# Staging buffers shared by the up-projection and down-projection phases, with the first down-projection reads issued early

A Trainium2 kernel in Tile, reviewed for correctness before it was run.

## The reference

~~~python
import jax, jax.numpy as jnp
from jax import lax
import numpy as np
D_MODEL = 1024
BATCH = 1
SEQ = 2048
DEPTH = 1
HEAD_DIM = 64
N_HEADS_FOX = D_MODEL // (2 * HEAD_DIM)
N_HEADS_SB = D_MODEL // (2 * HEAD_DIM)
D_FOX = N_HEADS_FOX * HEAD_DIM
D_SB = N_HEADS_SB * HEAD_DIM
D_MIX = D_FOX + D_SB
N_IN = 3 * D_FOX + 3 * D_SB + N_HEADS_FOX
BLOCK_Q = 128
D_FF = int(round(8 * D_MODEL / 3 / 64)) * 64
CONV_WIDTH = 3
N_MOD = 6
EPS = 1e-6
kernel_name = 'hybrid_fox_stickbreaking_convffn_adaln'
def rms_norm(x, g):
    xf = x.astype(jnp.float32)
    y = xf * lax.rsqrt(jnp.mean(xf * xf, axis=-1, keepdims=True) + EPS)
    return (y * g.astype(jnp.float32)).astype(x.dtype)
def split_heads(t, n_heads):
    B, S, _ = t.shape
    return t.reshape(B, S, n_heads, HEAD_DIM).transpose(0, 2, 1, 3)
def head_rms_norm(o, g):
    B, H, S, Dh = o.shape
    o = o.transpose(0, 2, 1, 3)
    return rms_norm(o, g.reshape(H, Dh)).reshape(B, S, H * Dh)
def to_blocks(t):
    B, H, S = t.shape[:3]
    nb = S // BLOCK_Q
    t = t.reshape((B, H, nb, BLOCK_Q) + t.shape[3:])
    return jnp.moveaxis(t, 2, 0)
def from_blocks(t):
    nb, B, H, bq, Dh = t.shape
    return jnp.moveaxis(t, 0, 2).reshape(B, H, nb * bq, Dh)
def forgetting_attention(q, k, v, log_f):
    S = q.shape[2]
    scale = HEAD_DIM ** -0.5
    F = jnp.cumsum(log_f.astype(jnp.float32), axis=-1)
    kpos = jnp.arange(S)
    nb = S // BLOCK_Q
    def one_block(args):
        i, q_blk, F_blk = args
        qpos = i * BLOCK_Q + jnp.arange(BLOCK_Q)
        s = jnp.einsum('bhqd,bhkd->bhqk', q_blk, k, preferred_element_type=jnp.float32) * scale
        s = s + F_blk[..., None] - F[:, :, None, :]
        causal = kpos[None, :] <= qpos[:, None]
        s = jnp.where(causal, s, -jnp.inf)
        p = jax.nn.softmax(s, axis=-1)
        return jnp.einsum('bhqk,bhkd->bhqd', p.astype(v.dtype), v)
    out = lax.map(one_block, (jnp.arange(nb), to_blocks(q), to_blocks(F)))
    return from_blocks(out)
def stick_breaking_attention(q, k, v):
    S = q.shape[2]
    scale = HEAD_DIM ** -0.5
    kpos = jnp.arange(S)
    nb = S // BLOCK_Q
    def one_block(args):
        i, q_blk = args
        qpos = i * BLOCK_Q + jnp.arange(BLOCK_Q)
        z = jnp.einsum('bhqd,bhkd->bhqk', q_blk, k, preferred_element_type=jnp.float32) * scale
        strict = kpos[None, :] < qpos[:, None]
        log_one_minus_beta = jnp.where(strict, jax.nn.log_sigmoid(-z), 0.0)
        rest = lax.cumsum(log_one_minus_beta, axis=3, reverse=True) - log_one_minus_beta
        log_a = jax.nn.log_sigmoid(z) + rest
        a = jnp.where(strict, jnp.exp(log_a), 0.0)
        return jnp.einsum('bhqk,bhkd->bhqd', a.astype(v.dtype), v)
    out = lax.map(one_block, (jnp.arange(nb), to_blocks(q)))
    return from_blocks(out)
def causal_depthwise_conv(u, w, b):
    C = u.shape[-1]
    y = lax.conv_general_dilated(
        u, w.astype(u.dtype).reshape(CONV_WIDTH, 1, C),
        window_strides=(1,), padding=[(CONV_WIDTH - 1, 0)],
        dimension_numbers=('NWC', 'WIO', 'NWC'), feature_group_count=C)
    return y + b.astype(u.dtype)
def setup_inputs(seed: int = 0) -> dict:
    key = jax.random.key(seed)
    ks = jax.random.split(key, 16)
    L, D = DEPTH, D_MODEL
    f32 = jnp.float32
    def nrm(k, shape, s):
        return jax.random.normal(k, shape, f32) * s
    return {
        'x': nrm(ks[0], (BATCH, SEQ, D), 1.0),
        'c': nrm(ks[1], (BATCH, D), 1.0),
        'w_ada': nrm(ks[2], (L, D, N_MOD * D), D ** -0.5),
        'b_ada': nrm(ks[3], (L, N_MOD * D), 0.02),
        'g_attn': 1.0 + nrm(ks[4], (L, D), 0.02),
        'w_in': nrm(ks[5], (L, D, N_IN), D ** -0.5),
        'b_fgate': 2.0 + nrm(ks[6], (L, N_HEADS_FOX), 0.5),
        'g_out_fox': 1.0 + nrm(ks[7], (L, D_FOX), 0.02),
        'g_out_sb': 1.0 + nrm(ks[8], (L, D_SB), 0.02),
        'w_out': nrm(ks[9], (L, D_MIX, D), D_MIX ** -0.5),
        'g_mlp': 1.0 + nrm(ks[10], (L, D), 0.02),
        'w_up': nrm(ks[11], (L, D, 2 * D_FF), D ** -0.5),
        'conv_w': nrm(ks[12], (L, CONV_WIDTH, 2 * D_FF), CONV_WIDTH ** -0.5),
        'conv_b': nrm(ks[13], (L, 2 * D_FF), 0.02),
        'w_down': nrm(ks[14], (L, D_FF, D), D_FF ** -0.5),
        'g_final': 1.0 + nrm(ks[15], (D,), 0.02),
    }
def reference(x, c, w_ada, b_ada, g_attn, w_in, b_fgate, g_out_fox, g_out_sb, w_out,
              g_mlp, w_up, conv_w, conv_b, w_down, g_final):
    sizes = [D_FOX, D_FOX, D_FOX, D_SB, D_SB, D_SB]
    offsets = np.cumsum(sizes).tolist()
    for l in range(DEPTH):
        mod = jax.nn.silu(c) @ w_ada[l] + b_ada[l]
        shift_a, scale_a, gate_a, shift_m, scale_m, gate_m = [
            m[:, None, :] for m in jnp.split(mod, N_MOD, axis=-1)]
        h = rms_norm(x, g_attn[l]) * (1.0 + scale_a) + shift_a
        proj = h @ w_in[l]
        q_f, k_f, v_f, q_s, k_s, v_s, f_logit = jnp.split(proj, offsets, axis=-1)
        log_f = jax.nn.log_sigmoid((f_logit + b_fgate[l]).astype(jnp.float32))
        o_fox = forgetting_attention(split_heads(q_f, N_HEADS_FOX), split_heads(k_f, N_HEADS_FOX),
                                     split_heads(v_f, N_HEADS_FOX), log_f.transpose(0, 2, 1))
        o_sb = stick_breaking_attention(split_heads(q_s, N_HEADS_SB), split_heads(k_s, N_HEADS_SB),
                                        split_heads(v_s, N_HEADS_SB))
        mix = jnp.concatenate([head_rms_norm(o_fox, g_out_fox[l]),
                               head_rms_norm(o_sb, g_out_sb[l])], axis=-1)
        x = x + gate_a * (mix @ w_out[l])
        h = rms_norm(x, g_mlp[l]) * (1.0 + scale_m) + shift_m
        u = causal_depthwise_conv(h @ w_up[l], conv_w[l], conv_b[l])
        u_gate, u_val = jnp.split(u, 2, axis=-1)
        x = x + gate_m * ((jax.nn.silu(u_gate) * u_val) @ w_down[l])
    return rms_norm(x, g_final)
_drawn_inputs = setup_inputs
def setup_inputs(seed=0):
    import zlib
    import numpy as np
    out = dict(_drawn_inputs(seed))
    spreads = {}
    factors = {'g_attn': 4.805,
     'g_out_fox': 7.924,
     'g_out_sb': 7.462,
     'g_mlp': 4.529,
     'conv_b': 5.551,
     'g_final': 2.85}
    for name, (base, spread) in spreads.items():
        noise = np.random.default_rng([zlib.crc32(name.encode()), seed]).standard_normal(out[name].shape)
        drawn = base * np.exp(spread * noise) if base else spread * noise
        out[name] = __import__('jax').numpy.asarray(drawn.astype(out[name].dtype))
    for name, factor in factors.items():
        out[name] = (out[name] * factor).astype(out[name].dtype)
    return out
~~~

## The kernel before

This version passed the check below.

Parts that the change does not touch are left out, as marked.

~~~python
from contextlib import ExitStack
import concourse.bass as bass
import concourse.tile as tile
from concourse import mybir
from concourse._compat import with_exitstack
from concourse.masks import make_identity
F32 = mybir.dt.float32
F32R = mybir.dt.float32r
BF16 = mybir.dt.bfloat16
AF = mybir.ActivationFunctionType
ALU = mybir.AluOpType
PSUM = bass.MemoryType.PSUM
DRAM = bass.MemoryType.DRAM
P = 128
S = 2048
D = 1024
KT = D // P
HD = 64
NH = 8
NPAIR = 8
TB = 512
NTB = S // TB
DFF = 2752
NFULL = DFF // P
REST = DFF - NFULL * P
EPS = 1e-6
BIG = 1e30
@with_exitstack
def kernel_body(ctx: ExitStack, tc: tile.TileContext, x, c, w_ada, b_ada, g_attn, w_in, b_fgate,
                      g_out_fox, g_out_sb, w_out, g_mlp, w_up, conv_w, conv_b, w_down, g_final, out):
    nc = tc.nc
    x, out = x[0], out[0]
    w_ada, w_in, w_out, w_up, conv_w, w_down = w_ada[0], w_in[0], w_out[0], w_up[0], conv_w[0], w_down[0]
    def f(t):
        return t.bitcast(F32)
# ... lines 36 to 38 left out
    const = ctx.enter_context(tc.tile_pool(name="const", bufs=1))
    dram = ctx.enter_context(tc.tile_pool(name="dram", bufs=1, space=DRAM))
    hs = [[dram.tile([P, 2, TB], F32, name=f"hs{t}_{k}") for k in range(KT)] for t in range(NTB)]
    os_ = [[dram.tile([P, TB], F32, name=f"os{p}_{t}") for t in range(NTB)] for p in range(NPAIR)]
    hms = [[dram.tile([P, 2 * TB], F32, name=f"hm{s}_{k}") for k in range(KT)] for s in range(2)]
    gs = [[dram.tile([P if k < NFULL else REST, 2 * TB], F32, name=f"g{k}_{s}") for s in range(2)]
          for k in range(NFULL + 1)]
    wos = [dram.tile([P, 2, D], F32, name=f"wos{k}") for k in range(KT)]
    x1s = [dram.tile([P, D], F32, name=f"x1s{t}") for t in range(S // P)]
    vs = {k: [[dram.tile([P, 4, 2, P], F32, name=f"vs_{k}{p}_{t}") for t in range(NTB)] for p in range(2)]
          for k in ("sb", "fox")}
    zs = [dram.tile([4 * NH, P], F32, name=f"zs{t}") for t in range(NTB)]
    log_f = dram.tile([NTB * NH, TB], F32, name="log_f")
    fs = dram.tile([NH, S], F32, name="fs")
    rstd = [dram.tile([2 * NPAIR, TB], F32, name=f"rstd{t}") for t in range(NTB)]
    gate_m = dram.tile([P, D], F32, name="gate_m")
    edge = const.tile([P, TB + 1], F32, name="edge")
# ... lines 56 to 58 left out
    ones = const.tile([P, P], F32, name="ones")
    nc.vector.memset(ones, 1.0)
    headsel = const.tile([P, 2], F32, name="headsel")
# ... lines 62 to 64 left out
    var = [const.tile([P, 4, 2 * NPAIR], F32, name=f"var{t}") for t in range(NTB)]
    epsc = const.tile([P, 1], F32, name="epsc")
    nc.vector.memset(epsc, EPS)
    cols = const.tile([P, P + 96], F32, name="cols")
    conv = const.tile([P, 4, 2 * NFULL + 1], F32, name="conv")
    cs = const.tile([P, KT], F32, name="cs")
    mod_a = const.tile([P, 2, KT], F32, name="mod_a")
    mod_m = const.tile([P, 2, KT], F32, name="mod_m")
    bf_c = const.tile([4 * NH, 1], F32, name="bf_c")
    R_GA, R_GM, R_GF, R_GS, R_BA = 0, 8, 16, 20, 24
    def rms_scale(pool, xts, tag, junk=None):
        n = len(xts)
        ss = pool.tile([P, n], F32, name=f"ss_{tag}", bufs=4)
        if junk is None:
            junk = pool.tile([P, D], BF16, name=f"junk_{tag}", bufs=1)
# ... lines 80 to 84 left out
    def modulate(pool, pst, xts, mod, dest, done, tag, lo_engine=None, affine_dve=False, junk=None, prepare=None):
# ... lines 86 to 93 left out
        for kt in range(KT):
# ... lines 95 to 99 left out
            hf = pool.tile([P, n], F32, name=f"hf_{tag}", bufs=2)
# ... lines 101 to 116 left out
    def open_pool(name, side=None, space=None):
        st = pools[name] = ExitStack()
        kw = dict(space=space) if space is not None else {}
        return st.enter_context(tc.tile_pool(name=name, bufs=1, side=side, reuse_waits="tile", **kw))
    def close_pool(*names):
        for name in names:
            pools.pop(name).close()
    psb = open_pool("psb", space=PSUM)
    psa = open_pool("psa", side="right", space=PSUM)
    sl_ = open_pool("sl")
    sb = open_pool("sb", side="right")
    px = open_pool("px", side="right")
    sm = open_pool("mod", side="right")
    def bank(pool, tag, bufs):
        return pool.tile([P, 512], F32, name=f"ps_{tag}", tag=tag, bufs=bufs)
# ... lines 132 to 135 left out
    def load_x(tb):
        xts = [px.tile([P, D], F32, name="xt", tag="xt", bufs=4) for _ in range(TB // P)]
# ... lines 138 to 140 left out
    def h_tile():
        return sl_.tile([P, 2, TB], F32R, name="hp", bufs=10)
    def wide():
        return f(h_tile()).rearrange("p a n -> p (a n)")
    crow = sm.tile([KT, P], F32, name="crow")
# ... lines 146 to 149 left out
    NR = R_BA + 6 * KT
    rows = sm.tile([NR, P], F32, name="rows")
# ... lines 152 to 160 left out
    gba = sm.tile([P, KT], F32, name="gba")
    nc.vector.scalar_tensor_tensor(gba, cols[:, R_BA + KT:R_BA + 2 * KT], 1.0, cols[:, R_GA:R_GA + KT], ALU.add, ALU.mult)
    def mod_cols(kt):
        w = sm.tile([P, KT, 2, P], F32, name="ada", bufs=3)
# ... lines 165 to 167 left out
        t = sm.tile([P, 2, P], F32, name="adas", bufs=2)
# ... lines 169 to 183 left out
    wfr = sm.tile([P, KT, NH], F32, name="wfr")
# ... lines 185 to 187 left out
    def forget_sums():
        z = sx.tile([NTB * NH, TB], F32, name="fz", tag="a", bufs=7)
        e = sx.tile([NTB * NH, TB], F32, name="fe", tag="a", bufs=7)
# ... lines 191 to 199 left out
        for t in range(NTB):
            e = sx.tile([NH, TB], F32, name="fl", tag="a", bufs=7)
            z = sx.tile([NH, TB], F32, name="fc", tag="a", bufs=7)
            nc.sync.dma_start(e, log_f[t * NH:(t + 1) * NH])
            nc.vector.tensor_tensor_scan(z, e, e, carry, ALU.add, ALU.bypass)
            carry = sx.tile([NH, 1], F32, name="carry", bufs=2)
            nc.vector.tensor_copy(carry, z[:, TB - 1:TB])
            nc.sync.dma_start(fs[:, t * TB:(t + 1) * TB], z)
    def load_w(kind, p):
        base = (0 if kind == "fox" else 3 * 512) + p * P
        lo_engine = nc.vector if (kind, p) == ("sb", 0) else None
        def load(tag, kt, first, step):
            raw = sl_.tile([P, 2, P], F32, name=f"raw_{tag}", tag="wraw", bufs=3)
# ... lines 213 to 215 left out
            w_ = sl_.tile([P, 2, n], F32R, name=f"w_{tag}", bufs=8)
# ... lines 217 to 234 left out
    def finish_proj(kind, p, tb, aq, w, hts, res, ak=None):
        i = units.index((kind, p, tb))
        more = 3 < i < 16
        Q = ex.tile([P, 2, 2, TB], F32R, name="Q") if more and i % 3 == 2 else sb.tile([P, 2, 2, TB], F32R, name="Q", bufs=2)
        K = ex.tile([P, 2, TB], F32R, name="K") if i in (5, 13) else sb.tile([P, 2, TB], F32R, name="K", bufs=5)
        V = sb.tile([P, 4, 2, P], F32R, name="V", bufs=6)
        q2 = sl_.tile([P, 2, TB], F32R, name="q2", bufs=2)
        k2 = sl_.tile([P, 2, TB], F32R, name="q2", bufs=2)
# ... lines 243 to 261 left out
        else:
            V1 = (ex.tile([P, 4, 2, P], F32R, name="V") if (kind, p) == ("sb", 2) else
                  sb.tile([P, 4, 2, P], F32R, name="V", bufs=6))
            forget = (kind, p) == ("sb", 0)
            step, width = (1, 2 * P + NH) if forget else (2, 2 * P)
            if forget:
                zn = px.tile([P, 4, NH], F32, name="zn", bufs=1)
# ... lines 269 to 285 left out
            if forget:
                b = pt()
                nc.tensor.transpose(b[0:4 * NH, 0:P], zn.rearrange("p t n -> p (t n)"), ident)
                zt = px.tile([4 * NH, P], F32, name="zt", bufs=1)
# ... lines 290 to 305 left out
    def norm_proj(tb, xts, w, res):
# ... lines 307 to 320 left out
        yield from modulate(px, pt, xts, mod_a, lambda kt: h_tile(), done, "a", nc.vector if tb == 0 else None, tb > 0,
                            f(sb.tile([P, 2, 2 * 2 * P], F32R, name="at", bufs=3)).rearrange("p a n -> p (a n)"),
# ... lines 323 to 329 left out
    class Group:
        def __init__(self, head, kts, blk, first, last, diag):
            self.head, self.kts, self.blk, self.first, self.last, self.diag = head, kts, blk, first, last, diag
        def turn(self):
            b = pt()
            self.at = at = sb.tile([P, 2, 2 * 2 * P], F32R, name="at", bufs=3)
# ... lines 336 to 355 left out
    class Head:
# ... lines 357 to 366 left out
        def finish(self):
            o, oT, hl, j2 = self.o, self.unit.oT, self.hl, self.j2
            o2 = sb.tile([HD, 2 * P], F32, name="o2", bufs=2)
# ... lines 370 to 375 left out
    class SbItem:
# ... lines 377 to 387 left out
        def weights(self, qi):
# ... lines 389 to 392 left out
            if last:
                head.right = getattr(head, "right", [None, None])
                if long_rows:
                    head.right[qi] = sx.tile([P, S + 1], F32, name="rw", bufs=3)
            if long_rows:
                r = head.right[qi][:, ch * 512:ch * 512 + need + 1]
            else:
                r = sx.tile([P, 512 + 1], F32, name="r", bufs=7)
            self.at[qi] = a = sx.tile([P, 512], F32, name="a", bufs=7)
# ... lines 402 to 410 left out
            else:
                nc.gpsimd.tensor_copy(r[:, need:need + 1], head.right[qi][:, 0:1])
                rev = r[:, 0:need + 1][:, ::-1]
                nc.vector.tensor_tensor_scan(rev, rev, rev, 1.0, ALU.mult, ALU.bypass)
            nc.gpsimd.tensor_mul(a[:, :need], a[:, :need], r[:, 1:need + 1])
            if not long_rows:
                head.right[qi] = r
    class FoxItem:
        def __init__(self, head):
# ... lines 420 to 426 left out
        def weights(self, qi, ch):
            head, n = self.head, self.head.n
            W = (2 * head.j + qi + 1) * P
            Fb = Fbs[head.unit.p][head.hl]
            ls = head.unit.ls
            if ch == 0:
                self.mn = None
                if n > 2:
                    self.rows[qi] = sx.tile([P, S], F32, name="p", bufs=4)
                elif qi == 0:
                    both = sx.tile([P, S], F32, name="p", bufs=4)
# ... lines 438 to 442 left out
            if ch == n - 1:
                diag = sx.tile([P, P], F32, name="Fd", bufs=3)
# ... lines 445 to 447 left out
            for lo, hi, add in cuts:
                m2 = sx.tile([P, 1], F32, name="mn", bufs=8)
# ... lines 450 to 457 left out
    def tick(n=1):
        for d in deferred:
            d[1] -= n
        while deferred and deferred[0][1] <= 0:
            deferred.pop(0)[0]()
    class Unit:
        def __init__(self, index):
# ... lines 465 to 468 left out
        def enter(self):
            enter_unit(self)
            self.res = results[self.kind, self.p]
            self.oT = sb.tile([P, TB], F32, name="oT", bufs=2)
            if self.kind == "fox":
                self.ls = sx.tile([P, 2, 4], F32, name="ls", bufs=2)
# ... lines 475 to 484 left out
        def head_var(self, j2):
            sq = sx.tile([P, 2 * P], F32, name="sq", bufs=1)
# ... lines 487 to 501 left out
    def attend(unit_list, behind, reach):
# ... lines 503 to 512 left out
        def forward(n):
            for parts in room():
                while parts and n > 0:
                    parts.pop(0)()
                    n -= 1
        room()
        while queue:
            unit, item, parts = queue[0]
            while parts:
                parts.pop(0)()
            owed = sum(len(parts) for parts in room())
            spread = max(1, -(-2 * len(item.groups) // 3))
            for gi, g in enumerate(item.groups):
                g.turn()
                forward(-(-owed * (gi + 1) // spread) - (owed - sum(len(parts) for parts in room())))
                if len(waiting) >= behind:
                    waiting.pop(0).add()
                waiting.append(g)
                tick()
                yield unit
            queue.pop(0)
            room()
        while waiting:
            waiting.pop(0).add()
            yield unit
    def fold_out(gt):
        for kt in range(KT):
            raw = wide()
            nc.sync.dma_start(raw, w_out[kt * P:(kt + 1) * P, :])
            for n in range(2):
                sl = slice(n * TB, (n + 1) * TB)
                nc.vector.scalar_tensor_tensor(raw[:, sl], raw[:, sl], cols[:, R_GF + kt:R_GF + kt + 1], gt[:, sl],
                                               ALU.mult, ALU.mult)
                w = h_tile()
# ... lines 547 to 549 left out
    def late_mod():
        cr = f(h_tile())[0:2 * NFULL + 1].rearrange("p a (b n) -> p (a b) n", b=4)[:, 0:4]
        for k in range(4):
            src = conv_w[k] if k < 3 else conv_b[0]
            for i in range(2):
                base = i * DFF
                nc.sync.dma_start(cr[i * NFULL:(i + 1) * NFULL, k],
                                  src[base:base + NFULL * P].rearrange("(t p) -> t p", p=P))
                nc.sync.dma_start(cr[2 * NFULL:2 * NFULL + 1, k, i * REST:(i + 1) * REST],
                                  src[base + NFULL * P:base + DFF].rearrange("(t p) -> t p", t=1))
        b = pt()
        for k in range(4):
            nc.tensor.transpose(b[:, k * P:k * P + 2 * NFULL + 1], cr[:, k], ident[:2 * NFULL + 1, :2 * NFULL + 1])
        nc.vector.tensor_copy(conv, b.rearrange("p (k n) -> p k n", k=4)[:, :, 0:2 * NFULL + 1])
        yield
        late = ((2, 0), (5, 1), (3, None), (4, None))
        for part, gate in late:
            wsum = wide()
            for kt in range(KT):
                w = wide()
                nc.sync.dma_start(w, w_ada[kt * P:(kt + 1) * P, part * D:(part + 1) * D])
                for n in range(0, D, 512):
# ... lines 572 to 578 left out
            if gate is not None:
                gt = wide()
                nc.sync.dma_start(gt, b_ada[0:1, part * D:(part + 1) * D].to_broadcast([P, D]))
                for n in range(2):
                    b = pt()
                    nc.tensor.matmul(b, ones, wsum[:, n * 512:(n + 1) * 512], start=True, stop=True)
                    nc.vector.tensor_add(gt[:, n * 512:(n + 1) * 512], b, gt[:, n * 512:(n + 1) * 512])
                    yield
                if gate == 0:
                    yield from fold_out(gt)
                else:
                    nc.sync.dma_start(gate_m, gt)
            else:
                cb = pt()
# ... lines 593 to 610 left out
    HT = 2 * P
    def head_scale(tb, b, pool):
# ... lines 613 to 616 left out
        r = pool.tile([8 * NPAIR, P], F32, name="rs", bufs=1)
# ... lines 618 to 620 left out
    def load_o(u, p):
        o = p2a.tile([P, HT], F32, name="o", bufs=3)
        nc.sync.dma_start(o, os_[p][u // 2][:, (u % 2) * HT:(u % 2 + 1) * HT])
        return o
    def make_mix(u, mix, pool, loaded=()):
        for p in range(NPAIR):
            o = loaded.pop(0) if loaded else load_o(u, p)
            r = p2a.tile([P, HT], F32, name="r", bufs=3)
            for h in range(2):
# ... lines 630 to 633 left out
            m = pool.tile([P, 2, HT], F32R, name="mix", bufs=8)
            split(m[:, 0], m[:, 1], o, nc.vector)
            mix.append(m)
            yield
    def out_proj(u, mix, x1_tile, acc_bank, xts):
        for t in range(2):
            row = u * HT + t * P
            xt = x1_tile()
            nc.sync.dma_start(xt, x[row:row + P, :])
            for n in range(2):
                b = acc_bank()
                for p in range(NPAIR):
                    for i, (a, bb) in enumerate(((0, 0), (0, 1), (1, 0))):
                        nc.tensor.matmul(b, mix[p][:, a, t * P:(t + 1) * P], wo[p][:, bb, n * 512:(n + 1) * 512],
                                         start=p == 0 and i == 0, stop=p == NPAIR - 1 and i == 2)
                    if p % 2:
                        yield
                nc.vector.tensor_add(xt[:, n * 512:(n + 1) * 512], b, xt[:, n * 512:(n + 1) * 512])
            nc.sync.dma_start(x1s[row // P], xt)
            xts.append(xt)
        yield
    mix0 = []
    def first_mix(loaded):
        mix = mix0
        for kt, _ in enumerate(make_mix(0, mix, p2a, loaded)):
            w = p2a.tile([P, 2, D], F32R, name=f"wo{kt}")
            nc.sync.dma_start(f(w), wos[kt])
            wo.append(w)
            yield
    def first_out():
        pair = sx.tile([P, S], F32, name="p", bufs=4)
        halves = [pair[:, :D], pair[:, D:]]
        yield from out_proj(0, mix0, lambda: halves.pop(0), lambda: bank(psc, "bc", 2), [])
    Fbs = {}
    tail = None
    lm = late_mod()
    plan = [Unit(i) for i in range(len(units))]
    made = [0]
    def fill_proj(target, limit=len(units)):
        while stock and made[0] < limit and taken[0] < target:
            if next(stock[0], StopIteration) is StopIteration:
                stock.pop(0)
                made[0] += 1
                continue
            taken[0] += 1
    def enter_unit(u):
        nonlocal tail, psc, p2a
        while made[0] <= u.index:
            taken_before = taken[0]
            fill_proj(taken_before + 1)
        if u.kind == "fox" and u.tb == 0:
            Fbs[u.p] = [[sx.tile([P, TB], F32, name="Fb", bufs=8) for _ in range(NTB)] for _ in range(2)]
            for t in range(NTB):
                for h in range(2):
                    nc.sync.dma_start(Fbs[u.p][h][t],
                                      fs[2 * u.p + h:2 * u.p + h + 1, t * TB:(t + 1) * TB].to_broadcast([P, TB]))
        if u.index >= len(units) - 2:
            head_scale(u.index - len(units) + 2, pt(), sx)
        if u.index == len(units) - 1:
            drain(lm)
            close_pool("sl", "psa")
            psc = open_pool("psc", side="right", space=PSUM)
            p2a = open_pool("p2a")
            tail = first_mix([load_o(0, p) for p in range(3)])
    def steps_of(i):
        return 0 if i >= len(units) else 18 if units[i][1] % 2 == 0 else 10
    def unit_proj(i):
        yield from proj_gen(units[i], xt0 if i == 0 else None)
    psc = p2a = ex = None
    wo = []
    stock = [unit_proj(i) for i in range(len(units))]
    taken = [0]
    long_rows = False
    while not made[0]:
        fill_proj(taken[0] + 1)
    close_pool("mod")
    sx = open_pool("sx", side="right")
    for u in plan[:3]:
        first = taken[0]
        for k, _ in enumerate(attend([u], 2, 1)):
            fill_proj(first + (k + 1) * 24 // u.count, u.index + 2)
        while made[0] <= u.index + 1:
            fill_proj(taken[0] + 1)
    tick(1 << 20)
    close_pool("sx", "px")
    ex = open_pool("ex", side="right")
    sx = open_pool("sx", side="right")
    long_rows = True
    base = taken[0]
    goal = 0
    seen = {}
    def amount(p):
        return sum(steps_of(i) for i in ((4, 5) if p == 0 else range(4 * p + 2, 4 * p + (5 if p == 3 else 6))))
    total = {p: sum(plan[4 * p + t].count for t in ((3,) if p == 0 else range(4))) for p in range(4)}
    for u in attend(plan[3:16], 2, 2):
        seen[u.p] = seen.get(u.p, 0) + 1
        if u.index == 4 and u.p == 1 and seen[1] == 1:
            forget_sums()
        fill_proj(base + sum(amount(p) for p in range(u.p)) + amount(u.p) * min(1, seen[u.p] / total[u.p]))
    tick(1 << 20)
    while made[0] <= 16:
        fill_proj(taken[0] + 1)
    close_pool("sx", "ex")
    ex = None
    sx = open_pool("fx", side="right")
    base = taken[0]
    seen = {}
    late = {}
    for u in attend(plan[16:], 2, 2):
        seen[u.index] = seen.get(u.index, 0) + 1
        share = seen[u.index] / u.count
        fill_proj(base + sum(steps_of(i) for i in range(17, u.index + 1)) + steps_of(u.index + 1) * min(1, share / 0.8))
        if tail is not None:
            next(tail, None)
        elif u.index > 16:
            while late.get(u.index, 0) < min(4, 4 * share):
                late[u.index] = late.get(u.index, 0) + 1
                next(lm, None)
    drain(tail)
    drain(first_out())
    tick(1 << 20)
    for t in range(2, NTB):
        head_scale(t, bank(psc, "bc", 2), p2a)
    close_pool("fx", "sb", "psb")
    psd = open_pool("psd", space=PSUM)
    ho = open_pool("hop0", side="right")
    wp = open_pool("wup", side="right")
    p2b = open_pool("p2b")
    NU = S // HT
    def finish_out(u, xts):
        sl = slice(u % 4 * HT, (u % 4 + 1) * HT)
        r = rms_scale(p2b, xts, "m")
        for i, xt in enumerate(xts):
            nc.vector.tensor_scalar_mul(xt, xt, r[:, i:i + 1])
        for kt in range(KT):
            ps = bank(psd, "t", 2)
            for i, xt in enumerate(xts):
                nc.tensor.transpose(ps[:, i * P:(i + 1) * P], xt[:, kt * P:(kt + 1) * P], ident)
            hf = p2b.tile([P, HT], F32, name="hf_m", bufs=2)
            nc.scalar.activation(hf, ps[:, :HT], AF.Identity, scale=mod_m[:, 0, kt:kt + 1],
                                 bias=mod_m[:, 1, kt:kt + 1])
            nc.scalar.dma_start(hms[u // 4][kt][:, sl], hf)
    def x1_tile():
        return p2b.tile([P, D], F32, name="x1", bufs=4)
    mixes = {}
    for u in range(NU):
        if u + 1 < NU:
            mixes[u + 1] = []
            drain(make_mix(u + 1, mixes[u + 1], p2b if u % 2 == 0 else p2a))
        xts = []
        if u:
            drain(out_proj(u, mixes[u], x1_tile, lambda: bank(psd, "o", 4), xts))
        else:
            for t in range(2):
                xts.append(x1_tile())
                nc.sync.dma_start(xts[t], x1s[t])
        finish_out(u, xts)
    close_pool("p2b", "p2a")
    ho1 = open_pool("hop1")
    up_ = open_pool("up")
    NK = KT // 2
    SB = 2 * TB
    def bank_a():
        return bank(psd, "o", 4)
    def bank_c():
        return bank(psd, "t", 2)
    obs = {}
    def h_operands(sblk, j):
        pool = ho if j == 0 else ho1
        xh = ho.tile([P, 2, SB], F32, name="xh", bufs=2)
        for i in range(2):
            nc.sync.dma_start(xh[:, i], hms[sblk][j + i * NK])
        b = pool.tile([P, 3, 2, TB], F32R, name=f"ob{j}")
        a = pool.tile([P, 4, 2, TB], F32R, name=f"oa{j}")
        tt = ho.tile([P, 2, TB], F32, name="tt", bufs=1)
        t4 = wp.tile([P, TB], F32, name="t4", tag="ws", bufs=3)
        b11, b12 = xh[:, 0, 0:TB], xh[:, 0, TB:SB]
        b21, b22 = xh[:, 1, 0:TB], xh[:, 1, TB:SB]
        def put(hi, lo, s):
            split(hi, lo, s, nc.vector)
        nc.gpsimd.tensor_sub(tt[:, 0], b22, b12)
        nc.gpsimd.tensor_sub(b12, b12, b11)
        nc.vector.tensor_sub(tt[:, 1], b22, b12)
        nc.vector.tensor_sub(t4, b21, tt[:, 1])
        put(b[:, 0:2, 0], b[:, 0:2, 1], tt)
        put(b[:, 2, 0], b[:, 2, 1], t4)
        put(a[:, 0, 0], a[:, 0, 1], b11)
        put(a[:, 1:3, 0], a[:, 1:3, 1], xh[:, 1].rearrange("p (a n) -> p a n", n=TB))
        put(a[:, 3, 0], a[:, 3, 1], b12)
        return [a[:, 0], b[:, 1], a[:, 1], a[:, 3], b[:, 0], a[:, 2], b[:, 2]], a
    def load_up(col_sets):
        raw = wp.tile([P, KT, P], F32, name="wuraw", bufs=3)
        at = 0
        for col, n in col_sets:
            nc.sync.dma_start(raw[:, :, at:at + n], w_up[:, col:col + n].rearrange("(k p) n -> p k n", p=P))
            at += n
        return raw
    def w_split(s):
        w = wp.tile([P, 2, NK, P], F32R, name="wu", bufs=7)
        split(w[:, 0], w[:, 1], s, nc.vector)
        return w
    def w_operands(ci):
        g, v = load_up([(ci * P, P)]), load_up([(DFF + ci * P, P)])
        a11, a12, a21, a22 = g[:, 0:NK], g[:, NK:KT], v[:, 0:NK], v[:, NK:KT]
        s3 = wp.tile([P, NK, P], F32, name="ws", tag="ws", bufs=3)
        s2 = wp.tile([P, NK, P], F32, name="ws", tag="ws", bufs=3)
        nc.gpsimd.tensor_sub(s3, a11, a21)
        nc.gpsimd.tensor_add(a21, a21, a22)
        nc.gpsimd.tensor_sub(s2, a21, a11)
        yield w_split(a11)
        yield w_split(s2)
        yield w_split(a12)
        nc.gpsimd.tensor_sub(a12, a12, s2)
        yield w_split(a21)
        yield w_split(s3)
        yield w_split(a12)
        yield w_split(a22)
    def product(b, w, o, j, first, last):
        for i, (p, q) in enumerate(((0, 0), (0, 1), (1, 0))):
            nc.tensor.matmul(b, w[:, p, j], o[:, q], start=first and i == 0, stop=last and i == 2,
                             skip_group_check=True)
    def snap():
        return up_.tile([P, TB], F32, name="snap", bufs=4)
    def y_tile():
        return up_.tile([P, SB + 2], F32, name="y", bufs=3)
    T0, T1 = slice(2, TB + 2), slice(TB + 2, SB + 2)
    def pair_first(ws, yg, yv):
        banks = [bank(psd, "o", 4), bank(psd, "o", 4), bank(psd, "o", 4), bank(psd, "o", 4),
                 bank(psd, "t", 2), bank(psd, "t", 2), bank(psc, "bc", 2)]
        for j in range(NK):
            for s in (1, 4, 6, 0, 2, 5, 3):
                product(banks[s], ws[s], obs[j][0][s], j, j == 0, j == NK - 1)
        b1, b6, b2, b5, b7, b3, b4 = banks
        p1, t, u3 = snap(), snap(), snap()
        nc.scalar.activation(p1, b1, AF.Copy)
        nc.vector.tensor_add(t, b6, p1)
        nc.vector.tensor_add(yg[:, T0], b2, p1)
        nc.vector.tensor_add(u3, b7, t)
        nc.vector.tensor_add(t, b5, t)
        nc.vector.tensor_add(yv[:, T1], b5, u3)
        nc.vector.tensor_add(yg[:, T1], b3, t)
        nc.vector.tensor_add(yv[:, T0], b4, u3)
    def pair(ws, nxt, yg, yv):
        def run(b, s, first):
            for j in range(NK):
                product(b, ws[s], obs[j][0][s], j, first and j == 0, j == NK - 1)
            if nxt is not None:
                later.append(next(nxt))
        later = []
        a = bank_a()
        run(a, 0, True)
        p1 = snap()
        nc.scalar.activation(p1, a, AF.Copy)
        b = bank_a()
        run(b, 1, True)
        t, w = snap(), snap()
        nc.vector.tensor_add(t, b, p1)
        run(a, 2, False)
        nc.scalar.activation(yg[:, T0], a, AF.Copy)
        run(b, 3, False)
        nc.vector.tensor_add(w, b, p1)
        c_ = bank_c()
        run(c_, 4, True)
        nc.vector.tensor_add(yv[:, T1], c_, w)
        run(b, 5, False)
        nc.vector.tensor_add(yg[:, T1], b, p1)
        run(c_, 6, False)
        nc.vector.tensor_add(yv[:, T0], c_, t)
        return later
    def conv_tile(y, idx, sblk):
        if sblk:
            nc.gpsimd.tensor_copy(y[:, 0:2], halo[:, idx])
        else:
            nc.gpsimd.memset(y[:, 0:2], 0.0)
            nc.gpsimd.tensor_copy(halo[:, idx], y[:, SB:SB + 2])
        u = up_.tile([P, SB], F32, name="u", bufs=3)
        nc.scalar.activation(u, y[:, 2:SB + 2], AF.Identity, scale=conv[:, 2, idx:idx + 1],
                             bias=conv[:, 3, idx:idx + 1])
        nc.vector.scalar_tensor_tensor(u, y[:, 1:SB + 1], conv[:, 1, idx:idx + 1], u, ALU.mult, ALU.add)
        nc.vector.scalar_tensor_tensor(u, y[:, 0:SB], conv[:, 0, idx:idx + 1], u, ALU.mult, ALU.add)
        return u
    halo = up_.tile([P, 2 * NFULL + 1, 2], F32, name="halo")
    for sblk in range(2):
        gen = w_operands(0)
        ws = []
        for j in range(NK):
            obs[j] = h_operands(sblk, j)
            ws.extend(next(gen) for _ in range(2 if j < 3 else 1))
        for ci in range(NFULL):
            nxt = w_operands(ci + 1) if ci + 1 < NFULL else None
            yg, yv = y_tile(), y_tile()
            if ci == 0:
                pair_first(ws, yg, yv)
                ws = list(nxt)
            else:
                ws = pair(ws, nxt, yg, yv)
            ug = conv_tile(yg, ci, sblk)
            nc.scalar.activation(ug, ug, AF.Silu)
            uv = conv_tile(yv, NFULL + ci, sblk)
            nc.vector.tensor_mul(ug, ug, uv)
            nc.sync.dma_start(gs[ci][sblk], ug)
        raw = load_up([(NFULL * P, REST), (DFF + NFULL * P, REST)])
        w1, w2 = w_split(raw[:, 0:NK]), w_split(raw[:, NK:KT])
        y = y_tile()
        a, b = bank_a(), bank_a()
        oa = [obs[j][1] for j in range(NK)]
        for j in range(NK):
            product(a, w1, oa[j][:, 0], j, j == 0, j == NK - 1)
        p1 = snap()
        nc.scalar.activation(p1, a, AF.Copy)
        for j in range(NK):
            product(b, w1, oa[j][:, 3], j, j == 0, False)
        for j in range(NK):
            product(a, w2, oa[j][:, 1], j, False, j == NK - 1)
        nc.scalar.activation(y[:, T0], a, AF.Copy)
        for j in range(NK):
            product(b, w2, oa[j][:, 2], j, False, j == NK - 1)
        nc.vector.tensor_add(y[:, T1], b, p1)
        u = conv_tile(y, 2 * NFULL, sblk)
        sg = up_.tile([P, SB], F32, name="u", bufs=3)
        nc.scalar.activation(sg[REST:P], u[0:REST], AF.Silu)
        nc.vector.tensor_mul(sg[REST:P], sg[REST:P], u[REST:P])
        nc.sync.dma_start(gs[NFULL][sblk], sg[REST:P])
    close_pool("up", "hop1", "wup", "hop0")
    dp = open_pool("down", side="right")
    def load(k, tb):
        n = P if k < NFULL else REST
        g = dp.tile([P, 2, TB], F32R, name="g", bufs=6)
        wraw = dp.tile([P, D], F32, name="wdraw", bufs=3)
        graw = dp.tile([P, TB], F32, name="graw", bufs=2)
        w = dp.tile([P, 2, D], F32R, name="wd", bufs=6)
        for r in range(P // n):
            nc.sync.dma_start(wraw[r * n:(r + 1) * n], w_down[k * P:k * P + n, :])
            nc.sync.dma_start(graw[r * n:(r + 1) * n], gs[k][tb // 2][:, tb % 2 * TB:(tb % 2 + 1) * TB])
        split(w[:, 0], w[:, 1], wraw, nc.vector)
        if n == P:
            split(g[:, 0], g[:, 1], graw)
        else:
            nc.scalar.activation(g[:, 0], graw, AF.Copy)
            nc.vector.tensor_sub(g[REST:P, 0], graw[REST:P], f(g[REST:P, 0]))
        return g, w
    de = open_pool("end")
    gm = de.tile([P, D], F32, name="gm")
    gf = de.tile([P, D], F32, name="gf")
    LAST = 4
    NKD = NFULL + 1
    for tb in range(NTB):
        if tb == 0:
            nc.sync.dma_start(gm, gate_m)
            nc.sync.dma_start(gf, g_final.rearrange("(o n) -> o n", o=1).to_broadcast([P, D]))
        banks = [[bank(psd, "o", 4) for _ in range(2)] for _ in range(2)]
        banks += [[bank(psd, "t", 2) for _ in range(2)], [bank(psc, "bc", 2) for _ in range(2)]]
        def step(k, g, w, t, n):
            seq = ((0, 0), (0, 1), (1, 0)) if k < NFULL else ((0, 0), (0, 1))
            for i, (a, b) in enumerate(seq):
                nc.tensor.matmul(banks[t][n], g[:, a, t * P:(t + 1) * P], w[:, b, n * TB:(n + 1) * TB],
                                 start=k == 0 and i == 0, stop=k == NKD - 1 and i == len(seq) - 1)
        tail = []
        for k in range(NKD):
            g, w = load(k, tb)
            if k >= NKD - LAST:
                tail.append((k, g, w))
                continue
            for t in range(4):
                for n in range(2):
                    step(k, g, w, t, n)
        for t in range(4):
            row = tb * 4 + t
            xt = de.tile([P, D], F32, name="xo", bufs=4)
            nc.sync.dma_start(xt, x1s[row])
            ss = de.tile([P, 2], F32, name="sl_f", bufs=4)
            r = de.tile([P, 1], F32, name="r_f", bufs=4)
            for n in range(2):
                sl = slice(n * TB, (n + 1) * TB)
                for k, g, w in tail:
                    step(k, g, w, t, n)
                y = de.tile([P, TB], F32, name="yo", bufs=4)
                nc.vector.tensor_mul(y, banks[t][n], gm[:, sl])
                nc.vector.tensor_add(xt[:, sl], xt[:, sl], y)
                junk = de.tile([P, TB], BF16, name="junk_f", bufs=2)
                nc.scalar.activation(junk, xt[:, sl], AF.Square, accum_out=ss[:, n:n + 1])
            nc.vector.tensor_add(r, ss[:, 0:1], ss[:, 1:2])
            nc.scalar.activation(r, r, AF.Sqrt, bias=epsc, scale=1.0 / D)
            nc.vector.reciprocal(r, r)
            for n, q in enumerate((nc.sync, nc.scalar)):
                sl = slice(n * TB, (n + 1) * TB)
                nc.vector.scalar_tensor_tensor(xt[:, sl], xt[:, sl], r, gf[:, sl], ALU.mult, ALU.mult)
                q.dma_start(out[row * P:(row + 1) * P, sl], xt[:, sl])
    close_pool("end", "down", "psd", "psc")
_INS = ['x', 'c', 'w_ada', 'b_ada', 'g_attn', 'w_in', 'b_fgate', 'g_out_fox', 'g_out_sb', 'w_out', 'g_mlp', 'w_up',
        'conv_w', 'conv_b', 'w_down', 'g_final']
def kernel(**inputs):
    import numpy as _np
    import concourse.bacc as _bacc
    import concourse.tile as _tile
    from concourse import mybir as _mybir
    from concourse.bass_utils import run_bass_kernel_spmd as _run
    nc = _bacc.Bacc("TRN2", target_bir_lowering=False, num_devices=1, dynamic_dma_scratch_size=1024)
    arrays, args = {}, []
    for name in _INS:
        a = _np.ascontiguousarray(inputs[name])
        arrays[f"in_{name}_dram"] = a
        args.append(nc.dram_tensor(f"in_{name}_dram", a.shape, _mybir.dt.from_np(a.dtype), kind="ExternalInput").ap())
    args.append(nc.dram_tensor("out_dram", (1, S, D), F32, kind="ExternalOutput").ap())
    with _tile.TileContext(nc, schedule_with_timeline_sim=True) as tc:
        kernel_body(tc, *args)
    r = _run(nc, [arrays], core_ids=[0])
    return r.results[0]["out_dram"]
~~~

## The change

The change gives the raw SBUF staging tiles two pools, `raws` and `narrow`, that stay open across the boundary between the up-projection and the down-projection. The four 4 KiB `wide` slots first carry the hidden-state halves for `h_operands` and later the raw `w_down` rows. This lets the reads for `k = 0, 1` of the first token block start during the last column pair of the second half, so their data is already on chip when the down pool opens. The split operands of the down phase become individually named tiles, created in an order chosen to place the first ones over memory that frees early.

~~~diff
--- before.py
+++ after.py
@@ -755,8 +755,9 @@
     for t in range(2, NTB):
         head_scale(t, bank(psc, "bc", 2), p2a)
     close_pool("fx", "sb", "psb")
     psd = open_pool("psd", space=PSUM)
+    rp = open_pool("raws", side="right")
     ho = open_pool("hop0", side="right")
     wp = open_pool("wup", side="right")
     p2b = open_pool("p2b")
     NU = S // HT
@@ -788,28 +789,33 @@
                 xts.append(x1_tile())
                 nc.sync.dma_start(xts[t], x1s[t])
         finish_out(u, xts)
     close_pool("p2b", "p2a")
+    np_ = open_pool("narrow")
     ho1 = open_pool("hop1")
     up_ = open_pool("up")
     NK = KT // 2
     SB = 2 * TB
     def bank_a():
         return bank(psd, "o", 4)
     def bank_c():
         return bank(psd, "t", 2)
+    def wide_raw():
+        return rp.tile([P, SB], F32, name="wide", bufs=4)
+    def narrow_raw():
+        return np_.tile([P, TB], F32, name="narrow", bufs=2)
     obs = {}
     def h_operands(sblk, j):
         pool = ho if j == 0 else ho1
-        xh = ho.tile([P, 2, SB], F32, name="xh", bufs=2)
+        xh = [wide_raw(), wide_raw()]
         for i in range(2):
-            nc.sync.dma_start(xh[:, i], hms[sblk][j + i * NK])
+            nc.sync.dma_start(xh[i], hms[sblk][j + i * NK])
         b = pool.tile([P, 3, 2, TB], F32R, name=f"ob{j}")
         a = pool.tile([P, 4, 2, TB], F32R, name=f"oa{j}")
         tt = ho.tile([P, 2, TB], F32, name="tt", bufs=1)
         t4 = wp.tile([P, TB], F32, name="t4", tag="ws", bufs=3)
-        b11, b12 = xh[:, 0, 0:TB], xh[:, 0, TB:SB]
-        b21, b22 = xh[:, 1, 0:TB], xh[:, 1, TB:SB]
+        b11, b12 = xh[0][:, 0:TB], xh[0][:, TB:SB]
+        b21, b22 = xh[1][:, 0:TB], xh[1][:, TB:SB]
         def put(hi, lo, s):
             split(hi, lo, s, nc.vector)
         nc.gpsimd.tensor_sub(tt[:, 0], b22, b12)
         nc.gpsimd.tensor_sub(b12, b12, b11)
@@ -817,9 +823,9 @@
         nc.vector.tensor_sub(t4, b21, tt[:, 1])
         put(b[:, 0:2, 0], b[:, 0:2, 1], tt)
         put(b[:, 2, 0], b[:, 2, 1], t4)
         put(a[:, 0, 0], a[:, 0, 1], b11)
-        put(a[:, 1:3, 0], a[:, 1:3, 1], xh[:, 1].rearrange("p (a n) -> p a n", n=TB))
+        put(a[:, 1:3, 0], a[:, 1:3, 1], xh[1].rearrange("p (a n) -> p a n", n=TB))
         put(a[:, 3, 0], a[:, 3, 1], b12)
         return [a[:, 0], b[:, 1], a[:, 1], a[:, 3], b[:, 0], a[:, 2], b[:, 2]], a
     def load_up(col_sets):
         raw = wp.tile([P, KT, P], F32, name="wuraw", bufs=3)
@@ -911,8 +917,15 @@
                              bias=conv[:, 3, idx:idx + 1])
         nc.vector.scalar_tensor_tensor(u, y[:, 1:SB + 1], conv[:, 1, idx:idx + 1], u, ALU.mult, ALU.add)
         nc.vector.scalar_tensor_tensor(u, y[:, 0:SB], conv[:, 0, idx:idx + 1], u, ALU.mult, ALU.add)
         return u
+    def read_down(k, tb):
+        n = P if k < NFULL else REST
+        wraw, graw = wide_raw(), narrow_raw()
+        for r in range(P // n):
+            nc.sync.dma_start(wraw[r * n:(r + 1) * n], w_down[k * P:k * P + n, :])
+            nc.sync.dma_start(graw[r * n:(r + 1) * n], gs[k][tb // 2][:, tb % 2 * TB:(tb % 2 + 1) * TB])
+        return wraw, graw
     halo = up_.tile([P, 2 * NFULL + 1, 2], F32, name="halo")
     for sblk in range(2):
         gen = w_operands(0)
         ws = []
@@ -921,8 +934,10 @@
             ws.extend(next(gen) for _ in range(2 if j < 3 else 1))
         for ci in range(NFULL):
             nxt = w_operands(ci + 1) if ci + 1 < NFULL else None
             yg, yv = y_tile(), y_tile()
+            if (sblk, ci) == (1, NFULL - 1):
+                early = [read_down(k, 0) for k in range(2)]
             if ci == 0:
                 pair_first(ws, yg, yv)
                 ws = list(nxt)
             else:
@@ -955,17 +970,26 @@
         nc.vector.tensor_mul(sg[REST:P], sg[REST:P], u[REST:P])
         nc.sync.dma_start(gs[NFULL][sblk], sg[REST:P])
     close_pool("up", "hop1", "wup", "hop0")
     dp = open_pool("down", side="right")
+    def g_tile(i):
+        return dp.tile([P, 2, TB], F32R, name=f"g{i}")
+    def wd_tile(i):
+        return dp.tile([P, 2, D], F32R, name=f"wd{i}")
+    gt = [g_tile(0), g_tile(1), g_tile(2)]
+    wt = [wd_tile(0)]
+    gt += [g_tile(3), g_tile(4)]
+    wt += [wd_tile(1)]
+    gt += [g_tile(5)]
+    wt += [wd_tile(i) for i in range(2, 6)]
+    loads = [0]
     def load(k, tb):
         n = P if k < NFULL else REST
-        g = dp.tile([P, 2, TB], F32R, name="g", bufs=6)
-        wraw = dp.tile([P, D], F32, name="wdraw", bufs=3)
-        graw = dp.tile([P, TB], F32, name="graw", bufs=2)
-        w = dp.tile([P, 2, D], F32R, name="wd", bufs=6)
-        for r in range(P // n):
-            nc.sync.dma_start(wraw[r * n:(r + 1) * n], w_down[k * P:k * P + n, :])
-            nc.sync.dma_start(graw[r * n:(r + 1) * n], gs[k][tb // 2][:, tb % 2 * TB:(tb % 2 + 1) * TB])
+        i = loads[0] % 6
+        loads[0] += 1
+        g = gt.pop(0) if gt else g_tile(i)
+        w = wt.pop(0) if wt else wd_tile(i)
+        wraw, graw = early.pop(0) if early else read_down(k, tb)
         split(w[:, 0], w[:, 1], wraw, nc.vector)
         if n == P:
             split(g[:, 0], g[:, 1], graw)
         else:
@@ -1018,9 +1042,9 @@
             for n, q in enumerate((nc.sync, nc.scalar)):
                 sl = slice(n * TB, (n + 1) * TB)
                 nc.vector.scalar_tensor_tensor(xt[:, sl], xt[:, sl], r, gf[:, sl], ALU.mult, ALU.mult)
                 q.dma_start(out[row * P:(row + 1) * P, sl], xt[:, sl])
-    close_pool("end", "down", "psd", "psc")
+    close_pool("end", "down", "narrow", "raws", "psd", "psc")
 _INS = ['x', 'c', 'w_ada', 'b_ada', 'g_attn', 'w_in', 'b_fgate', 'g_out_fox', 'g_out_sb', 'w_out', 'g_mlp', 'w_up',
         'conv_w', 'conv_b', 'w_down', 'g_final']
 def kernel(**inputs):
     import numpy as _np
~~~

## The check

The check is the build for the chip, then a run in the instruction-level simulator with its race detector on. The run must end, and the outputs must be finite and agree with the reference within bounds. The ways it can end:

A. it passes
B. a data race: two accesses to the same memory (SBUF, PSUM or DRAM) that nothing orders, a PSUM bank conflict among them
C. a semaphore race: a wait that different increments can meet, or an increment or clear that is not ordered with a wait and can change what the wait sees
D. deadlock or hang: instructions wait on each other for ever, whether the build finds the cycle, the simulator stops, or the run times out
E. NaN or inf turns up in an output or on the way
F. wrong values: finite, but they differ from the reference by more than the check allows
G. a read of memory that was never written or still holds another tile's data, or an access out of bounds
H. the build refuses the kernel: no space, an operand or instruction that the hardware rules do not allow, or a check of the builder such as low-precision accumulation
I. the chip stops the program with an error

## The review, before the run

**Space.** This is the first risk, because `narrow` adds 4 KiB on the left while `hop1` and `up` are live. Bytes per partition:
- Right, up phase: `raws` 4×4096 = 16384. `hop0` is now 12288 + 16384 + 4096 = 32768. `wup` is 6144 + 12288 + 28672 = 47104. The sum is 96256, as before, since the old `xh` took 2×8192.
- Left, up phase: `narrow` 4096, `hop1` 3×28672 = 86016, `up` about 33216. The sum is 123328 plus constants.
- Left, output-projection phase, unchanged and known to fit: `p2a` about 88576 and `p2b` about 36992, together 125568 plus constants, beside the same 96256 on the right.

The new up phase is therefore about 2.2 KB smaller than a phase that already built. With roughly 6 KB of constants it totals about 225.6 KB. The Trainium skill's SBUF page gives 224 KiB (229376 bytes) active per partition, and the kernel asks for only 1024 bytes of DMA scratch. The down phase is far smaller: 16384 + 73728 on the right and about 39 KB plus constants on the left.

**Pool order.** The right stack is `raws`, `hop0`, `wup`, and the left is `narrow`, `hop1`, `up`. `close_pool("up", "hop1", "wup", "hop0")` pops only the tops, and `raws` and `narrow` survive. The final close takes `end` then `narrow`, and `down` then `raws`. Both sides are last-in, first-out.

**`wide`, 4 slots.** Each `h_operands` call takes two, giving 8 tiles per half and 16 in all. `early` takes two, and later loads take one each.
- `early` reuses the slots of `h_operands(1, 2)`, whose last readers are its `put` calls.
- Those calls wait for the half-0 operands and for earlier `tt` and `ws` tiles to be released, which is earlier work.
- Nothing in the up phase asks for `wide` after `early`, so holding these slots cannot block it.

**`narrow`, 2 slots.** `early` fills both. The `graw` of `k = 2` waits for the split of `k = 0`. That split waits for `g0`, hence for the `hop0` and `wup` tiles underneath to be released. Those releases need nothing from `narrow`, so there is no cycle.

**DRAM order.** The early reads use `gs[k][tb // 2]` with `tb = 0`, so `gs[0][0]` and `gs[1][0]`. Both were written in the `sblk = 0` trip, and the read is traced at `(1, NFULL - 1)`. It is a tracked read after write on DRAM tiles. Reading a half-1 tile there would have been wrong, but the index does not.

**Pairing.** `early` holds `k = 0, 1` in order, and `load` is first called with `tb = 0`, `k = 0, 1`. Afterwards the list is empty and `read_down(k, tb)` runs.

**Named operand tiles.** `gt` pops g0 to g5 and `wt` pops wd0 to wd5, matching `i = loads[0] % 6`.
- There are 22 loads per block. In block 0 the held tail is loads 18 to 21, names 0 to 3.
- Block 1 starts on names 4 and 5, then waits for name 0. That wait is for tail matmuls earlier in program order.
- Four held tiles against six names leaves two free, as with the former `bufs=6`.

**Shapes and initialisation.**
- A wide tile is `[P, SB]` with `SB = 1024 = D`, so it fits both `hms` and a `w_down` row block.
- `xh[1].rearrange("p (a n) -> p a n", n=TB)` gives the same `[P, 2, TB]`. A tile is rearranged directly elsewhere too (`zn.rearrange`).
- For `k = 21` the two 64-row copies still fill all partitions. `g[:, 1]` is not written there and not read, because `seq` has two entries.

**Names.** `gt` is local in `late_mod` and a parameter in `fold_out`, so the new outer `gt` does not reach them. `early` is bound before `load` runs.

**PSUM and numerics.** Banks, start and stop flags, engines and arithmetic order are untouched.

**Least trust:** the SBUF total in the up phase, where the margin is a few kilobytes, and the crossing of `early` over the pool boundary. Both close on the counts above.

Chances: A 0.90, B 0.015, C 0.005, D 0.03, E 0.005, F 0.01, G 0.01, H 0.02, I 0.005.

Forecast: A

## The result

The version passed the check. It also gave the right result on a Trainium2 chip.

## An earlier try

An earlier version of this change deadlocked:

~~~text
DeadlockException: Deadlock detected!
Tile xo_29484 (needed by I-29485, InstDMACopy from kernel.py::1036) is waiting for a slot of tag 'xo' (without tag= or offset=, a tile's tag is its name) of pool 'end' (bufs=4); all of that tag's slots are held by xo_28650, xo_28693, xo_28736, xo_28779.
If the tiles on a line above must be live at the same time, raise bufs= for their tag or give some of them another tag.
  line 1071, in kernel: with _tile.TileContext(nc, schedule_with_timeline_sim=True) as tc:
~~~

From that version to this one:

~~~diff
--- before.py
+++ after.py
@@ -750,18 +750,19 @@
                 late[u.index] = late.get(u.index, 0) + 1
                 next(lm, None)
     drain(tail)
     drain(first_out())
     tick(1 << 20)
     for t in range(2, NTB):
         head_scale(t, bank(psc, "bc", 2), p2a)
     close_pool("fx", "sb", "psb")
     psd = open_pool("psd", space=PSUM)
+    rp = open_pool("raws", side="right")
     ho = open_pool("hop0", side="right")
     wp = open_pool("wup", side="right")
     p2b = open_pool("p2b")
     NU = S // HT
     def finish_out(u, xts):
         sl = slice(u % 4 * HT, (u % 4 + 1) * HT)
         r = rms_scale(p2b, xts, "m")
         for i, xt in enumerate(xts):
             nc.vector.tensor_scalar_mul(xt, xt, r[:, i:i + 1])
@@ -783,48 +784,53 @@
         xts = []
         if u:
             drain(out_proj(u, mixes[u], x1_tile, lambda: bank(psd, "o", 4), xts))
         else:
             for t in range(2):
                 xts.append(x1_tile())
                 nc.sync.dma_start(xts[t], x1s[t])
         finish_out(u, xts)
     close_pool("p2b", "p2a")
+    np_ = open_pool("narrow")
     ho1 = open_pool("hop1")
     up_ = open_pool("up")
     NK = KT // 2
     SB = 2 * TB
     def bank_a():
         return bank(psd, "o", 4)
     def bank_c():
         return bank(psd, "t", 2)
+    def wide_raw():
+        return rp.tile([P, SB], F32, name="wide", bufs=4)
+    def narrow_raw():
+        return np_.tile([P, TB], F32, name="narrow", bufs=2)
     obs = {}
     def h_operands(sblk, j):
         pool = ho if j == 0 else ho1
-        xh = ho.tile([P, 2, SB], F32, name="xh", bufs=2)
+        xh = [wide_raw(), wide_raw()]
         for i in range(2):
-            nc.sync.dma_start(xh[:, i], hms[sblk][j + i * NK])
+            nc.sync.dma_start(xh[i], hms[sblk][j + i * NK])
         b = pool.tile([P, 3, 2, TB], F32R, name=f"ob{j}")
         a = pool.tile([P, 4, 2, TB], F32R, name=f"oa{j}")
         tt = ho.tile([P, 2, TB], F32, name="tt", bufs=1)
         t4 = wp.tile([P, TB], F32, name="t4", tag="ws", bufs=3)
-        b11, b12 = xh[:, 0, 0:TB], xh[:, 0, TB:SB]
-        b21, b22 = xh[:, 1, 0:TB], xh[:, 1, TB:SB]
+        b11, b12 = xh[0][:, 0:TB], xh[0][:, TB:SB]
+        b21, b22 = xh[1][:, 0:TB], xh[1][:, TB:SB]
         def put(hi, lo, s):
             split(hi, lo, s, nc.vector)
         nc.gpsimd.tensor_sub(tt[:, 0], b22, b12)
         nc.gpsimd.tensor_sub(b12, b12, b11)
         nc.vector.tensor_sub(tt[:, 1], b22, b12)
         nc.vector.tensor_sub(t4, b21, tt[:, 1])
         put(b[:, 0:2, 0], b[:, 0:2, 1], tt)
         put(b[:, 2, 0], b[:, 2, 1], t4)
         put(a[:, 0, 0], a[:, 0, 1], b11)
-        put(a[:, 1:3, 0], a[:, 1:3, 1], xh[:, 1].rearrange("p (a n) -> p a n", n=TB))
+        put(a[:, 1:3, 0], a[:, 1:3, 1], xh[1].rearrange("p (a n) -> p a n", n=TB))
         put(a[:, 3, 0], a[:, 3, 1], b12)
         return [a[:, 0], b[:, 1], a[:, 1], a[:, 3], b[:, 0], a[:, 2], b[:, 2]], a
     def load_up(col_sets):
         raw = wp.tile([P, KT, P], F32, name="wuraw", bufs=3)
         at = 0
         for col, n in col_sets:
             nc.sync.dma_start(raw[:, :, at:at + n], w_up[:, col:col + n].rearrange("(k p) n -> p k n", p=P))
             at += n
         return raw
@@ -906,43 +912,37 @@
         else:
             nc.gpsimd.memset(y[:, 0:2], 0.0)
             nc.gpsimd.tensor_copy(halo[:, idx], y[:, SB:SB + 2])
         u = up_.tile([P, SB], F32, name="u", bufs=3)
         nc.scalar.activation(u, y[:, 2:SB + 2], AF.Identity, scale=conv[:, 2, idx:idx + 1],
                              bias=conv[:, 3, idx:idx + 1])
         nc.vector.scalar_tensor_tensor(u, y[:, 1:SB + 1], conv[:, 1, idx:idx + 1], u, ALU.mult, ALU.add)
         nc.vector.scalar_tensor_tensor(u, y[:, 0:SB], conv[:, 0, idx:idx + 1], u, ALU.mult, ALU.add)
         return u
-    def read_down(k, tb, wraw, graw):
+    def read_down(k, tb):
         n = P if k < NFULL else REST
+        wraw, graw = wide_raw(), narrow_raw()
         for r in range(P // n):
             nc.sync.dma_start(wraw[r * n:(r + 1) * n], w_down[k * P:k * P + n, :])
             nc.sync.dma_start(graw[r * n:(r + 1) * n], gs[k][tb // 2][:, tb % 2 * TB:(tb % 2 + 1) * TB])
-    early = []
-    def early_down():
-        raws = [ho.tile([P, 2, SB], F32, name="xh", bufs=2) for _ in range(2)]
-        for k, (w, g) in enumerate(((raws[0][:, 0], raws[1][:, 1, 0:TB]), (raws[0][:, 1], raws[1][:, 1, TB:SB]))):
-            read_down(k, 0, w, g)
-            early.append((w, g))
-        nc.sync.dma_start(raws[1][:, 0], w_down[2 * P:3 * P, :])
-        early.append((raws[1][:, 0], None))
+        return wraw, graw
     halo = up_.tile([P, 2 * NFULL + 1, 2], F32, name="halo")
     for sblk in range(2):
         gen = w_operands(0)
         ws = []
         for j in range(NK):
             obs[j] = h_operands(sblk, j)
             ws.extend(next(gen) for _ in range(2 if j < 3 else 1))
         for ci in range(NFULL):
             nxt = w_operands(ci + 1) if ci + 1 < NFULL else None
             yg, yv = y_tile(), y_tile()
             if (sblk, ci) == (1, NFULL - 1):
-                early_down()
+                early = [read_down(k, 0) for k in range(2)]
             if ci == 0:
                 pair_first(ws, yg, yv)
                 ws = list(nxt)
             else:
                 ws = pair(ws, nxt, yg, yv)
             ug = conv_tile(yg, ci, sblk)
             nc.scalar.activation(ug, ug, AF.Silu)
             uv = conv_tile(yv, NFULL + ci, sblk)
             nc.vector.tensor_mul(ug, ug, uv)
@@ -974,36 +974,27 @@
     def g_tile(i):
         return dp.tile([P, 2, TB], F32R, name=f"g{i}")
     def wd_tile(i):
         return dp.tile([P, 2, D], F32R, name=f"wd{i}")
     gt = [g_tile(0), g_tile(1), g_tile(2)]
     wt = [wd_tile(0)]
     gt += [g_tile(3), g_tile(4)]
     wt += [wd_tile(1)]
     gt += [g_tile(5)]
-    rawt = [[dp.tile([P, D], F32, name="wdraw", bufs=3) for _ in range(3)],
-            [dp.tile([P, TB], F32, name="graw", bufs=2) for _ in range(2)]]
     wt += [wd_tile(i) for i in range(2, 6)]
     loads = [0]
     def load(k, tb):
         n = P if k < NFULL else REST
         i = loads[0] % 6
         loads[0] += 1
         g = gt.pop(0) if gt else g_tile(i)
         w = wt.pop(0) if wt else wd_tile(i)
-        wraw, graw = early.pop(0) if early else (None, None)
-        if graw is None:
-            graw = rawt[1].pop(0) if rawt[1] else dp.tile([P, TB], F32, name="graw", bufs=2)
-            if wraw is None:
-                wraw = rawt[0].pop(0) if rawt[0] else dp.tile([P, D], F32, name="wdraw", bufs=3)
-                read_down(k, tb, wraw, graw)
-            else:
-                nc.sync.dma_start(graw, gs[k][tb // 2][:, tb % 2 * TB:(tb % 2 + 1) * TB])
+        wraw, graw = early.pop(0) if early else read_down(k, tb)
         split(w[:, 0], w[:, 1], wraw, nc.vector)
         if n == P:
             split(g[:, 0], g[:, 1], graw)
         else:
             nc.scalar.activation(g[:, 0], graw, AF.Copy)
             nc.vector.tensor_sub(g[REST:P, 0], graw[REST:P], f(g[REST:P, 0]))
         return g, w
     de = open_pool("end")
     gm = de.tile([P, D], F32, name="gm")
@@ -1046,19 +1037,19 @@
                 junk = de.tile([P, TB], BF16, name="junk_f", bufs=2)
                 nc.scalar.activation(junk, xt[:, sl], AF.Square, accum_out=ss[:, n:n + 1])
             nc.vector.tensor_add(r, ss[:, 0:1], ss[:, 1:2])
             nc.scalar.activation(r, r, AF.Sqrt, bias=epsc, scale=1.0 / D)
             nc.vector.reciprocal(r, r)
             for n, q in enumerate((nc.sync, nc.scalar)):
                 sl = slice(n * TB, (n + 1) * TB)
                 nc.vector.scalar_tensor_tensor(xt[:, sl], xt[:, sl], r, gf[:, sl], ALU.mult, ALU.mult)
                 q.dma_start(out[row * P:(row + 1) * P, sl], xt[:, sl])
-    close_pool("end", "down", "psd", "psc")
+    close_pool("end", "down", "narrow", "raws", "psd", "psc")
 _INS = ['x', 'c', 'w_ada', 'b_ada', 'g_attn', 'w_in', 'b_fgate', 'g_out_fox', 'g_out_sb', 'w_out', 'g_mlp', 'w_up',
         'conv_w', 'conv_b', 'w_down', 'g_final']
 def kernel(**inputs):
     import numpy as _np
     import concourse.bacc as _bacc
     import concourse.tile as _tile
     from concourse import mybir as _mybir
     from concourse.bass_utils import run_bass_kernel_spmd as _run
     nc = _bacc.Bacc("TRN2", target_bir_lowering=False, num_devices=1, dynamic_dma_scratch_size=1024)
~~~

## Which parts matter

Each of these was run through the same check:

- the change without its part at lines 803 to 811 (from `xh = ho.tile([P, 2, SB], F32, name="xh", bufs=2)`) of the kernel before: was refused by the build ("AssertionError: activation partition size mismatch: AP[0] has 128 partitions, AP[1] has 2 partitions /   line 933, in kernel_body: obs[j] = h_operands(sblk, j) /   line 827, in h_operands: put(a[:, 1:3, 0], a[:, 1:3, 1], xh[1].rearrange("p (a n) -> p a n", n=TB))")
- the change without its part at lines 959 to 1022 (from `def load(k, tb):`) of the kernel before: was refused by the build ("FailWithoutRetryException: tile pool 'raws' is still open when its TileContext ends; release it before the context ends (for a tc.tile(), call free() on the tile) /   line 1053, in kernel: with _tile.TileContext(nc, schedule_with_timeline_sim=True) as tc:")

## Why

**Staging lifetime.** `wide` lives in `raws` and `narrow` in its own pool. Each is opened before the up-phase pools on its own side, and both are closed only in `close_pool("end", "down", "narrow", "raws", "psd", "psc")`. The line `close_pool("up", "hop1", "wup", "hop0")` therefore ends no pool that still holds an early raw tile. The `down` tiles may reuse `hop0` and `wup` memory, but not the memory their own inputs sit in.

**The earlier try.** It took the early buffers as `xh` tiles from `hop0` and read them in `load`, after `hop0` had been closed. It also opened `wdraw` and `graw` in `down`: 3×4096 + 2×2048 = 16384 bytes, exactly the size of the two 8192-byte `xh` slots.

That version deadlocked. In code order the four `xo` holders come first. Each is released only after its output DMAs, which follow its block's tail matmuls. The waiter is a later `xo` tile, needed by a DMA. So the later tile waits for earlier ones that never finished. Four `xo` tiles per `tb` with `bufs=4` is the same in the version that passes, so `xo` is probably where the stall showed rather than where it began.

A possible origin is in that version's `load`. One tile, `raws[1]`, held the weights of `k = 2` and the activations of `k = 0` and `1`. In code order, the `graw` DMA of `k = 2` precedes the weight split that reads `raws[1]` last. If `graw` was placed over `raws[1]`, the earlier DMA waited for a release that the later split must give. That alone closes no cycle, because the weight split does not read `graw` and ready work may be reordered. The message names no such pair and addresses are not printed, so the origin remains a guess.

In this version each early tile serves one load, the hidden-state halves and the `w_down` rows share one tag, and no raw tag lies in `down`.

**Slots.** `early` takes two `wide` tiles, after all eight of the second half have been requested. Their readers are the subtractions and `put` calls in `h_operands`, which precede the last column pair in code. `narrow` has two slots and `early` fills both. The third waits for the split of `k = 0`, which, once its inputs are read, waits for up-phase tiles under `g0`; none of those needs `narrow`.

**Operand names.** `i = loads[0] % 6` with 22 loads per block puts the four tail loads of block 0, 18 to 21, on names 0 to 3. Names 4 and 5 serve the next two loads. The wait for name 0 is on matmuls earlier in code.

**Values.** `read_down(k, 0)` reads `gs[0][0]` and `gs[1][0]`, written in the `sblk = 0` trip, so the early read has a producer earlier in code that Tile tracks. Index 1 there would have fetched other tokens and given wrong values (not run). `SB` equals `D`, so a `wide` tile fits both uses.

**Space.** `xh` took 16384 bytes and `wide` takes 4×4096, the same. `narrow` adds 4096 beside `hop1` and `up`, which still leaves the left side below the earlier `p2a` and `p2b` phase.

**Parts left out.** Without the `xh` edit, `xh[1]` indexes a partition of the old tile and the build reports a partition mismatch. Without the part that runs from `load` to the final close, the build finds `raws` still open. Both show that the edits must go together; neither tests ordering.

**Not settled.** No run changes only the pool of the early tiles, only the third early read, or only the separate raw tags. Which of these ended the deadlock is therefore open. A different opening order for `raws` is not run.

## On a chip

This version also gave the right result on a Trainium2 chip, which the result states; how often it was run is not shown. The runs shown contain no timing, so whether the early reads save time is open. By the Trainium skill's DMA page, DMAs on one queue are not ordered in completion, so reuse of the raw tiles rests on the semaphores Tile emits and not on both reads being issued from `nc.sync`.

## The review in hindsight

The forecast was right. The step that decided it was following the staging tiles across the pool boundary: "That split waits for `g0`, hence for the `hop0` and `wup` tiles underneath to be released. Those releases need nothing from `narrow`, so there is no cycle." The earlier try deadlocked when its staging tiles came from `hop0`, so this was the right place to look.

The space argument was also sound. It compared the new up phase with the output-projection phase, which the passing kernel had already built, so an exact figure for the constants was not needed.

One claim was firmer than the code allows: "`early` reuses the slots of `h_operands(1, 2)`". The code fixes the order of first writes within a tag, but does not print which slot a tile gets. The conclusion does not depend on it, because the readers of every earlier `wide` tile come before `early` in code.

## What to carry to other kernels

When data is fetched in one phase and read in the next, put its buffer in a pool that outlives both, and check that no tile of the next phase can be placed over it while its reader is still to come. The earlier try kept such buffers in a pool closed at the boundary, among other differences, and deadlocked; the version with longer-lived pools passed. A deadlock message names the tile that waits, which may be far downstream: here the named tag kept the same `bufs` in the version that passed.
